# Two-layer modulated transformer with three attention branches and sixteen-expert mixture

A Trainium2 kernel in raw Bass, and a series of changes to it. Each change is traced through the code, then its result is given.

The kernel runs two layers on 512 tokens (256 latent, 256 context). Each layer computes modulation rows, projections, three attention branches, a gated merge, and a routed mixture of sixteen experts in which each token is sent to two of them. The sync engine streams weights into six `ring` slots, the tensor engine multiplies into eight PSUM banks, and the scalar and vector engines evacuate, normalise and route. The gpsimd queue stores modulation rows to `mod_d`, scatters token rows to `hs_d`, loads them per expert, stores expert outputs to `y_d` and gathers them back. Experts are processed in an order chosen at run time, with full or half row blocks and a conditional overflow loop for tokens beyond an expert's block. Every cross-engine order is a hand-written semaphore count, and the vector engine orders its own dependent instructions through `link`.

## The inputs

The reference program's inputs, by name, type and shape:

~~~text
x: float32 [1, 256, 1024]
c: float32 [1, 1024]
ctx: float32 [1, 256, 1024]
c_ctx: float32 [1024]
w_mod: float32 [2, 1024, 6144]
b_mod: float32 [2, 6144]
norm1: float32 [2, 1024]
norm2: float32 [2, 1024]
w_in: float32 [2, 1024, 6144]
q_norm_a: float32 [2, 64]
k_norm_a: float32 [2, 64]
sink_b: float32 [2, 8]
rpb_n: float32 [2, 8, 15, 31]
w_branch: float32 [2, 3, 512, 1024]
w_out: float32 [2, 1024, 1024]
w_router: float32 [1024, 16]
router_bias: float32 [16]
w_e_gate: float32 [2, 16, 1024, 512]
w_e_up: float32 [2, 16, 1024, 512]
w_e_down: float32 [2, 16, 512, 1024]
final_norm: float32 [1024]
~~~

## The kernel

This version passes the check below. Parts that the changes do not touch are left out, as marked.

~~~python
from contextlib import ExitStack
import concourse.bass as bass
from concourse import mybir
F32 = mybir.dt.float32
F16 = mybir.dt.float16
BF16 = mybir.dt.bfloat16
I32 = mybir.dt.int32
ALU = mybir.AluOpType
ACT = mybir.ActivationFunctionType
AX = mybir.AxisListType.X
P = 128
D = 1024
KD = D // P
L = 2
SEQ, CTX = 256, 256
NT = (SEQ + CTX) // P
NLAT = SEQ // P
DH = 64
H = 8
NB = 3
BW = H * DH
GRID_W = 64
CW = 512
NE = 16
NBIAS = 4
NPROB = 6
HALF = P // 2
HEAVY = (7, 2)
NG = 4
DFF = 512
CAP = P
PASS = NE * CAP
NMOD = 6 * D // CW
RING = (0, 1, 3, 4, 2, 5)
AHEAD = 3
H1_ROWS = (6, 7, 8, 9)
MOD_GAP = 8
MOD_BANK = (0, 1, 2, 3, 0, 1, 2, 3, 0, 1, 2, 3, 0, 4, 5, 0, 4, 5, 3, 4, 0, 1, 2, 3)
SLOTS = 6
UNIT = KD * CW
EPS = 1e-6
NEG = -1e30
A, B, N = range(NB)
Q_COL = (0, 768, 1536)
KV_COL = (512, 1280)
KN_COL, VN_COL, GATE_COL = 2048, 2560, 3072
T_IDENT = 0
T_ROPEC = T_IDENT + P
T_ROPES = T_ROPEC + NLAT * DH
T_IOTA = T_ROPES + NLAT * DH
T_RANK = T_IOTA + P
T_EBASE = T_RANK + NE
T_EPS = T_EBASE + NE
T_COLS = T_EPS + 1
M_BAND = 0
M_COLWIN = M_BAND + NLAT * CW
M_COLS = M_COLWIN + SEQ
H_PRE = 0
H_ONE = H_PRE + P
H_TOK = H_ONE + P
H_COLS = H_TOK + NT
def queries(l):
    return range(NT if l == 0 else NLAT)
def proj_units(l):
    nq = len(queries(l))
    return [("kvab", NT), ("qa", nq), ("qb", nq), ("kn", NT), ("vn", NT), ("qn", nq)]
def proj_jobs(l):
    return [(u, t) for u, n in proj_units(l) for t in range(n)]
def att_pairs(l):
    return [(b, t, j) for b in range(NB) for t in queries(l) for j in range(H // 2)]
def head(b, j, side):
    return 2 * j + side if b == N else 4 * side + j
NAT = [sum(sum(u != "vn" for u, _ in proj_jobs(x)) for x in range(l + 1)) for l in range(L)]
def biased(b, t):
    return b == B or (b == N and t < NLAT)
def merge_jobs(l):
    return [(n, half, t) for n in range(NB) for half in range(2) for t in queries(l)]
def before(jobs, l):
    return sum(len(jobs(x)) for x in range(l))
def full_rows(l, q):
    if q < 2:
        return True
    return q % 2 == 0 if l == 0 else q < 2 + HEAVY[l]
def first_row(l, q):
    return sum(CAP if full_rows(l, i) else HALF for i in range(q))
def fulls(n):
    return sum(full_rows(*divmod(i, NE)) for i in range(n))
def y_stores(l, q):
    return sum(1 if full_rows(*divmod(i, NE)) else 2 for i in range(NE * l + q + 1) if i % 2 == q % 2)
def stored_before(l, q):
    return y_stores(l, q) - (1 if full_rows(l, q) else 2)
def out_jobs(l):
    return [(t, half) for t in queries(l) for half in range(2)]
def plan_units():
    sections, landed, held = [], {}, {}
    total = [0] * SLOTS
    last = [None] * SLOTS
    def put(key, slot, dmas):
        order.append((key, slot, last[slot]))
        total[slot] += 16 * dmas
        landed[key] = (slot, total[slot])
        last[slot] = key
    for l in range(L):
        order = []
        names = [("mod", l, j) for j in range(MOD_GAP * l, NMOD)]
        names += [(u, l) for u, _ in proj_units(l)]
        names += [(x, l) for n in range(NB) for x in (f"wb{n}", f"g{n}0", f"g{n}1")] + [("wo0", l), ("wo1", l)]
        if l == 0:
            names += [("mod", 1, j) for j in range(MOD_GAP)]
        first = SLOTS - len(names) % SLOTS if l == 0 else 0
        for i, name in enumerate(names):
            put(name, RING[(first + i) % SLOTS], 2 if name[0] in ("kvab", "wb0", "wb1") else 1)
        sections.append(order)
        for s in range(SLOTS):
            held[l, s] = (last[s], total[s])
            total[s] += 16 * (NE // 2)
            last[s] = ("expert", l, s)
    return sections, landed, held
def build(nc, t_in, out):
    x, c, ctx_in, c_ctx = t_in["x"], t_in["c"], t_in["ctx"], t_in["c_ctx"]
    sections, landed, held = plan_units()
    mod_d = nc.dram_tensor("mod_d", [L, 2, 6 * D], F32, kind="Internal").ap()
    hs_d = [nc.dram_tensor(f"hs_d{l}", [first_row(l, NE) + (NT - 1) * PASS, D], F32, kind="Internal").ap() for l in range(L)]
    h2_d = [nc.dram_tensor(f"h2_d{l}", [len(queries(l)) * P, D], F32, kind="Internal").ap() for l in range(L)]
    y_d = [nc.dram_tensor(f"y_d{l}", [first_row(l, NE) + (NT - 1) * PASS, D], F32, kind="Internal").ap() for l in range(L)]
    with ExitStack() as es:
        def sb(name, shape, dt=F32):
            return es.enter_context(nc.sbuf_tensor(name + "_sb", shape, dt))
        def sem(name):
            return es.enter_context(nc.semaphore(name))
        ring = sb("ring", [P, SLOTS, KD, CW])
        X = sb("X", [P, NT, D])
        HT = sb("HT", [P, KD, NT * P])
        QR = sb("QR", [P, NB * 4 * NT * P])
        KR = sb("KR", [P, 6 * D])
        MB = sb("MB", [P, 4 * D])
        WK = sb("WK", [P, 2 * D])
# ... lines 138 to 167 left out
        bank = [es.enter_context(nc.psum_tensor(f"bank{i}", [P, CW], F32)) for i in range(8)]
        ident = tab[:, T_IDENT:T_IDENT + P]
        WR = [ring[:, s] for s in range(SLOTS)]
# ... lines 171 to 176 left out
        Y = KR[:, 0:4096].rearrange("p (t n) -> p t n", t=NT)
        gout = KR[:, 4096:6144].rearrange("p (s n) -> p s n", s=2)
        modb = MB[:, :].rearrange("p (s a n) -> p s a n", s=2, a=2)
        r_sc, r_sel, r_key, r_o1, r_o2, r_pos = (
            MB[:, NT * NE * i:NT * NE * (i + 1)].rearrange("p (t e) -> p t e", t=NT) for i in range(6))
        r_o12 = MB[:, NT * NE * 3:NT * NE * 5].rearrange("p (k t e) -> p k t e", k=2, t=NT)
        r_pair = MB[:, 512:512 + NT * NG * 6].rearrange("p (g k) -> p g k", k=6)
        r_g, r_gk = (MB[:, 640 + NT * NG * i:640 + NT * NG * (i + 1)].rearrange("p (t g) -> p t g", t=NT)
                     for i in range(2))
        r_num, r_base, r_light, r_move, r_row, r_rank = (MB[:, 1024 + NE * i:1040 + NE * i] for i in range(6))
        r_more = MB[:, 1280:1280 + NE * NE].rearrange("p (a b) -> p a b", a=NE)
        r_two = MB[:, 1536:1536 + 2 * NT * NE].rearrange("p (k t e) -> p k t e", k=2, t=NT)
        slotf = MB[:, 704:704 + 2 * NT].rearrange("p (k t) -> p k t", k=2)
        nat = [MB[:, 512 * i:512 * i + 512] for i in range(2)]
        hn_a, rope1, rope2, hsq = (MB[:, 512 * i:512 * i + 512] for i in range(2, 6))
        sbank = [bank[0], bank[1], bank[2], bank[7]]
# ... lines 193 to 195 left out
        PT = [WK[:, 1024 + 512 * i:1536 + 512 * i].rearrange("p (k q) -> p k q", k=4) for i in range(2)]
# ... lines 197 to 200 left out
                [QR[:, 4 * D:5 * D], QR[:, 5 * D:6 * D], KR[:, 0:D], KR[:, D:2 * D]]]
        bmod = [QR[0:2, CW * j:CW * j + CW] for j in range(NMOD)] +\
               [QR[0:2, 4 * D + CW * j:4 * D + CW * j + CW] for j in range(4)] +\
               [KR[0:2, CW * j:CW * j + CW] for j in range(4)] + [WK[0:2, CW * j:CW * j + CW] for j in range(4)]
        nrow = [[KR[0:2, 2 * D:3 * D], KR[0:2, 0:D]], [KR[0:2, 2 * D:3 * D]] * 2]
        mrow = [KR[0:2, c0:c0 + CW] for c0 in (3 * D, 3 * D + CW, D, D + CW)]
        crow = X[0:2, 3, :]
        h2n = [QR[:, D * t:D * t + D] for t in range(NT)]
        hg = [QR[:, D * i:D * i + D] for i in range(2)]
        hgT = [QR[:, 2 * D + D * i:3 * D + D * i].rearrange("p (k n) -> p k n", k=KD) for i in range(2)]
        esg = QR[:, 4096:4608]
        ea = QR[:, 4608:5120]
        eaT = QR[:, 5120:5632].rearrange("p (k n) -> p k n", k=4)
# ... lines 214 to 288 left out
        out_store = sem("out_store")
        sp = [{n: sem(f"sp{l}_{n}") for n in (
            "onehot", "idx_mm", "idx", "pad", "rows_in", "w_in", "hg_tr", "hgT", "up_mm", "silu", "a", "a_tr", "aT",
            "down_mm", "y", "stored", "step")} for l in range(L)]
        def releases(key):
            if key[0] == "mod":
                return mod_mm, NMOD * key[1] + key[2] + 1
            if key[0] == "expert":
                _, l, s = key
                done = (eg_mm, eu_mm, ed_mm)[s % 3]
                n = NE * l + NE - 1 + s // 3
                return done, n * (2 if s % 3 == 2 else 1)
            name, l = key
            if name in ("wo0", "wo1"):
                return out_mm, before(out_jobs, l) + len(out_jobs(l))
            if name.startswith("wb"):
                return branch_mm, before(merge_jobs, l) + (int(name[2]) + 1) * 2 * len(queries(l))
            if name.startswith("g"):
                n, half = int(name[1]), int(name[2])
                return gate_mm, before(merge_jobs, l) + (2 * n + half + 1) * len(queries(l))
            n = 0
            for u, tiles in proj_units(l):
                n += tiles
                if u == name:
                    return proj_mm, before(proj_jobs, l) + n
        block = es.enter_context(nc.Block())
        @block.sync
        def _(eng):
# ... lines 317 to 344 left out
            def expert_source(l, e, j):
                w = t_in[("w_e_gate", "w_e_up", "w_e_down")[j]]
                w = w[l, e] if isinstance(e, int) else w[l, bass.ds(e, 1)].rearrange("o k n -> (o k) n")
                return w.rearrange("(k p) n -> p k n", p=P)
            def load_expert(l, q, e, j):
                slot = 3 * (q % 2) + j
                if q < 2:
                    eng.wait_ge(*releases(held[l, slot][0]))
                else:
                    n = NE * l + q - 1
                    eng.wait_ge((eg_mm, eu_mm, ed_mm)[j], n * (2 if j == 2 else 1))
                dst = wdown[slot] if j == 2 else WR[slot]
                eng.dma_start(dst, expert_source(l, e, j)).then_inc(w_in_slot[slot], 16)
            def load_bias(l, n):
                t, h = divmod(n, H)
                for half in range(2):
                    r = 2 * t + half
                    dst = bias[n % NBIAS][GRID_W * half:GRID_W * half + GRID_W].rearrange("c (i k) -> c i k", i=4)
                    eng.dma_start(dst, t_in["rpb"][l, h, 7 - r:11 - r].rearrange("i c k -> c i k"))\
                        .then_inc(bias_in[n % NBIAS], 16)
            def load_biases(l):
                pairs = att_pairs(l)
                first = before(att_pairs, l) + pairs.index((N, 0, 0))
                eng.wait_ge(nat_copied, NAT[l])
                for n in range(NLAT * H):
                    if n >= NBIAS:
                        eng.wait_ge(nm_ready, 2 * first + n - NBIAS + 1)
                    load_bias(l, n)
            for l in range(L):
                for i, (key, slot, prev) in enumerate(sections[l]):
                    if prev == ("wb0", l):
                        load_biases(l)
                    if l == 0 and i == 1:
                        eng.wait_ge(c_in, 32)
                        eng.wait_ge(tab_in, 16)
                    if l == 0 and AHEAD <= i < NMOD:
                        eng.wait_ge(mod_mm, i - AHEAD + 1)
                    if key == ("qa", 1):
                        for t in range(NT):
                            eng.wait_ge(ygat_in[t], 32)
                    load(key, slot, prev)
                for q, j in ((0, 0), (0, 1), (1, 0), (1, 1), (0, 2)):
                    load_expert(l, q, q, j)
# ... lines 388 to 395 left out
                load_expert(l, NE - 1, here, 2)
                eng.wait_ge(flag_ready, l + 1)
                most = eng.value_load(flag[0:1, 0:1], min_val=0, max_val=NT * P)
                with eng.If(most > CAP):
                    q = sp[l]
                    for i in range(2):
                        eng.wait_ge(y_out[i], 16 * y_stores(l, NE - 2 + i))
                    with eng.Fori(0, NT - 1) as r:
                        with eng.Fori(0, NE) as e:
# ... lines 405 to 412 left out
        def _(eng):
            dma = eng.dma_start
            def load_bmod(l, dst, first):
                n = dst.shape[-1]
                dma(dst, t_in["b_mod"][l, CW * first:CW * first + n].unsqueeze(0).broadcast_to([2, n]))\
                    .then_inc(bmod_in[l], 16)
            def load_norm(l, i):
                dma(nrow[l][i], t_in[("norm1", "norm2")[i]][l].unsqueeze(0).broadcast_to([2, D]))\
                    .then_inc(bmod_in[l], 16)
            def store_mod(l, j):
                i = NMOD * l + j
                eng.wait_ge(mod_row, i + 1)
                dma(mod_d[l, :, CW * j:CW * j + CW], mrow[i % (2 if l else 4)]).then_inc(mod_store[i % 4], 16)
            def mod_stored(count):
                for i in range(4):
                    eng.wait_ge(mod_store[i], 4 * count)
            def load_modb(l, first):
                for s in range(2):
                    for a, part in ((0, first + 1), (1, first)):
                        dma(modb[:, s, a], mod_d[l, s, part * D:(part + 1) * D].unsqueeze(0).broadcast_to([P, D]))\
                            .then_inc(modb_in, 16)
# ... lines 434 to 436 left out
            for j in range(NMOD):
                store_mod(0, j)
                if j == 3:
                    mod_stored(4)
                    eng.wait_ge(sq_done, NT)
                    load_modb(0, 0)
            dma(masks[:, :], t_in["masks"]).then_inc(const_in, 16)
            dma(tabh[:, :], t_in["tabh"]).then_inc(const_in, 16)
            dma(sink[:, :, :], t_in["sink_b"].unsqueeze(0).broadcast_to([P, L, H])).then_inc(const_in, 16)
            dma(rbias[:, :], t_in["router_bias"].unsqueeze(0).broadcast_to([P, NE])).then_inc(const_in, 16)
            dma(wr[:, :, :], t_in["w_router"].rearrange("(k p) e -> p k e", p=P)).then_inc(const_in, 16)
            def load_gout(l, part):
                for s in range(2):
                    dma(gout[:, s], mod_d[l, s, part * D:(part + 1) * D].unsqueeze(0).broadcast_to([P, D]))\
                        .then_inc(gout_in, 16)
            for l in range(L):
                nq = len(queries(l))
                M0, M = before(att_pairs, l), len(att_pairs(l))
                for i, name in enumerate(("q_norm_a", "k_norm_a")):
                    dma(gq[:, i], t_in[name][l].unsqueeze(0).broadcast_to([P, DH])).then_inc(gq_in, 16)
                if l == 0:
                    eng.wait_ge(const_in, 80)
                eng.wait_ge(nat_copied, NAT[l])
                some = t_in["x"][:, 0:HALF].broadcast_to([first_row(l, NE) // HALF, HALF, D])
                dma(hs_d[l][0:first_row(l, NE)].rearrange("(c p) d -> c p d", p=HALF), some).then_inc(rows_set, 16)
                for n in range(NLAT * H):
                    i = n % NBIAS
                    eng.wait_ge(bias_in[i], 32 * ((l * NLAT * H + n) // NBIAS + 1))
                    eng.tensor_tensor(bias[i], bias[i], masks[:, M_COLWIN:M_COLWIN + SEQ],
                                      ALU.add).then_inc(bias_ready, 1)
                eng.wait_ge(pv_mm, M0 + M)
# ... lines 468 to 475 left out
                for t in range(nq):
                    eng.wait_ge(hn_ready, NT * (2 * l + 1) + t + 1)
                    dma(h2_d[l][P * t:P * t + P], h2n[t]).then_inc(h2_store[t % 2], 16)
                eng.wait_ge(x_att, before(out_jobs, l) + 2 * nq)
                load_gout(l, 5)
                if l == 0:
                    store_mod(1, 0)
                for i in range(2):
                    eng.wait_ge(h2_store[i], 8 * (NT * l + nq))
                eng.wait_ge(rows_set, 16 * (l + 1))
                eng.wait_ge(slot_ready, l + 1)
                for t in range(nq):
# ... lines 488 to 490 left out
                eng.wait_ge(rows_put, 32 * (NT * l + nq))
                def load_rows(q):
                    n = NE * l + q
                    rows = CAP if full_rows(l, q) else HALF
                    if n >= 2:
                        eng.wait_ge(hg_tr, n - 1)
                    dma(hg[q % 2][0:rows], hs_d[l][first_row(l, q):first_row(l, q) + rows]).then_inc(hg_in[q % 2], 16)
                load_rows(0)
                load_rows(1)
                if l == 0:
                    for j in range(1, 5):
                        store_mod(1, j)
                    load_norm(1, 1)
                    for j in range(5, MOD_GAP):
                        store_mod(1, j)
                    eng.wait_ge(flag_ready, 1)
                    load_bmod(1, WK[0:2, 0:2 * D], MOD_GAP)
                    load_modb(1, 0)
                for q in range(NE):
                    if q + 2 < NE:
                        load_rows(q + 2)
                    n = NE * l + q
                    eng.wait_ge(yd_lo, n + 1)
                    eng.wait_ge(yd_hi, fulls(n + 1))
                    if full_rows(l, q):
                        dma(y_d[l][first_row(l, q):first_row(l, q) + CAP], yd[q % 2]).then_inc(y_out[q % 2], 16)
                    else:
                        for half in range(2):
                            rows = slice(first_row(l, q), first_row(l, q) + HALF)
                            dma(y_d[l][rows, CW * half:CW * half + CW],
                                yd[q % 2][HALF * half:HALF * half + HALF, 0:CW]).then_inc(y_out[q % 2], 16)
                for i in range(2):
                    eng.wait_ge(y_out[i], 16 * y_stores(l, NE - 2 + i))
                def gather_outputs(table):
                    for t in range(nq):
                        for k in range(2):
                            eng.indirect_dma_start(ygat[t][k], None, table,
                                                   bass.IndirectOffsetOnAxis(ap=slot_i[:, k, t:t + 1], axis=0))\
                                .then_inc(ygat_in[t], 16)
                eng.wait_ge(flag_ready, l + 1)
                most = eng.value_load(flag[0:1, 0:1], min_val=0, max_val=NT * P)
                with eng.If(most > CAP):
                    q = sp[l]
                    with eng.Fori(0, NT - 1) as r:
                        with eng.Fori(0, NE) as e:
                            n = r * NE + e
                            eng.wait_ge(q["idx"], n + 1)
                            eng.tensor_tensor(sp_pad[:, :], rbias[:, 0:1], rbias[:, 0:1], ALU.add).then_inc(q["pad"], 1)
                            eng.indirect_dma_start(hg[0], None, h2_d[l],
                                                   bass.IndirectOffsetOnAxis(ap=sp_idx[:, 0:1], axis=0))\
                                .then_inc(q["rows_in"], 16)
                            eng.wait_ge(q["pad"], n + 1)
                            eng.wait_ge(q["y"], n + 1)
                            row = r * PASS + e * CAP + first_row(l, NE)
                            dma(y_d[l][bass.ds(row, CAP)], yd[0]).then_inc(q["stored"], 16)
                            eng.wait_ge(q["stored"], 16 * (n + 1))
                    gather_outputs(y_d[l])
                with eng.If(most <= CAP):
                    gather_outputs(y_d[l][0:first_row(l, NE)])
                if l == 0:
                    for j in range(MOD_GAP, NMOD):
                        store_mod(1, j)
            dma(modb[:, 0, 0], t_in["final_norm"].unsqueeze(0).broadcast_to([P, D])).then_inc(const_in, 16)
            for t in range(NLAT):
                eng.wait_ge(hn_ready, NT * 3 + NLAT + t + 1)
                dma(out[0, P * t:P * t + P], hn[t % 2]).then_inc(out_store, 16)
            eng.wait_ge(out_store, 16 * NLAT)
        @block.scalar
        def _(eng):
            act = eng.activation
            eng.dma_start(crow[0:1], c).then_inc(c_in, 16)
            eng.dma_start(crow[1:2], c_ctx.unsqueeze(0)).then_inc(c_in, 16)
            eng.dma_start(tab[:, :], t_in["tab"]).then_inc(tab_in, 16)
            eng.wait_ge(cT_mm, 1)
            act(cT[:, :, :].rearrange("p k s -> p (k s)"), bank[7][:, 0:2 * KD], ACT.Silu).then_inc(cT_ready, 1)
            for t in range(NLAT):
                eng.dma_start(X[:, t], x[0, P * t:P * t + P]).then_inc(x_in, 16)
# ... lines 568 to 570 left out
            def norm_root(t, squares):
                nonlocal n_norm
                act(squares[t], X[:, t], ACT.Square, accum_out=ssq[:, t:t + 1]).then_inc(sq_done, 1)
                n_norm += 1
                eng.wait_ge(sq_done, n_norm)
                act(rms[:, t:t + 1], ssq[:, t:t + 1], ACT.Sqrt, bias=tab[:, T_EPS:T_EPS + 1], scale=1.0 / D)\
                    .then_inc(rms_done, 1)
            def copy_h(n, t):
                eng.wait_ge(h_tr, n + 1)
                for g in range(2):
                    src = bank[4 + 2 * (t % 2) + g][:, :].rearrange("p (k q) -> p k q", k=4)
                    act(HT[:, 4 * g:4 * g + 4, P * t:P * t + P], src, ACT.Copy).then_inc(h_copied, 1)
            n_sq = 0
            n_nat = 0
            n_v = 0
            for l in range(L):
# ... lines 587 to 598 left out
                for i in range(4):
                    eng.wait_ge(mod_store[i], 4 * NMOD * (l + 1))
                jobs = proj_jobs(l)
                late = []
# ... lines 603 to 683 left out
                for t in range(nq):
                    eng.wait_ge(y_tr, (NT * l) + t + 1)
                    for g in range(2):
                        src = bank[4 + 2 * (t % 2) + g][:, :].rearrange("p (k q) -> p k q", k=4)
                        act(HT[:, 4 * g:4 * g + 4, P * t:P * t + P], src, ACT.Copy).then_inc(y_copied, 1)
                for t in range(nq):
                    eng.wait_ge(x_att, before(out_jobs, l) + 2 * (t + 1))
# ... lines 691 to 697 left out
                def copy_hgT(q):
# ... lines 699 to 706 left out
                    else:
                        src = bank[6][:, :].rearrange("p (k q) -> p k q", k=KD)
                        act(hgT[q % 2][:, :, 0:HALF], src, ACT.Copy).then_inc(hgT_copied, 1)
                def silu(q):
                    n = NE * l + q
# ... lines 712 to 716 left out
                    else:
                        act(esg[0:HALF], bank[0][HALF:P, :], ACT.Silu).then_inc(silu_done, 1)
                def store_hi(q):
                    n = NE * l + q
                    if full_rows(l, q):
                        eng.wait_ge(ed_mm, 2 * n + 2)
                        if n >= 2:
                            eng.wait_ge(y_out[q % 2], 16 * stored_before(l, q))
                        act(yd[q % 2][:, CW:D], bank[5][:, :], ACT.Copy).then_inc(yd_hi, 1)
                copy_hgT(0)
                silu(0)
# ... lines 728 to 733 left out
                store_hi(NE - 1)
                eng.wait_ge(flag_ready, l + 1)
                most = eng.value_load(flag[0:1, 0:1], min_val=0, max_val=NT * P)
                with eng.If(most > CAP):
                    q = sp[l]
                    for i in range(2):
                        eng.wait_ge(y_out[i], 16 * y_stores(l, NE - 2 + i))
                    with eng.Fori(0, (NT - 1) * NE) as n:
                        eng.wait_ge(q["hg_tr"], n + 1)
# ... lines 743 to 751 left out
        def _(eng):
            tt, ts, stt = eng.tensor_tensor, eng.tensor_scalar, eng.scalar_tensor_tensor
            steps = [0]
            def link(ins):
                ins.then_inc(dve_step, 1)
                steps[0] += 1
                eng.wait_ge(dve_step, steps[0])
            def mod_rows(i):
                l, j = divmod(i, NMOD)
                if j == 0:
                    eng.wait_ge(bmod_in[l], 16 * 3)
                if i == NMOD + MOD_GAP:
                    eng.wait_ge(bmod_in[l], 16 * 5)
                eng.wait_ge(mod_mm, i + 1)
                n = 2 if l else 4
                if i >= n:
                    eng.wait_ge(mod_store[(i - n) % 4], 16 * ((i - n) // 4 + 1))
                row, b, made = mrow[i % n], bmod[i], bank[MOD_BANK[i]][0:2, :]
                part, half = divmod(j, 2)
                if part in (1, 4):
                    link(tt(row, made, b, ALU.add))
                    stt(row, row, 1.0, nrow[l][part // 4][:, CW * half:CW * half + CW], ALU.add, ALU.mult)\
                        .then_inc(mod_row, 1)
                else:
                    tt(row, made, b, ALU.add).then_inc(mod_row, 1)
            n_hn = 0
            n_norm = 0
            def inverse_root(t):
                nonlocal n_norm
                n_norm += 1
                eng.wait_ge(rms_done, n_norm)
                link(eng.reciprocal(rstd[:, t:t + 1], rms[:, t:t + 1]))
# ... lines 784 to 801 left out
            for l in range(L):
                nq = len(queries(l))
                eng.wait_ge(gq_in, 32 * (l + 1))
                def heads(v, k):
                    return v.rearrange("p (h d) -> p h d", h=k)
                def normed(pb, k, gain, scale_in_root):
# ... lines 808 to 810 left out
                    if scale_in_root:
                        ts(hss[:, 0:k], hss[:, 0:k], DH * EPS, None, ALU.add).then_inc(hms_done, 1)
                    else:
                        ts(hss[:, 0:k], hss[:, 0:k], 1.0 / DH, EPS, ALU.mult, ALU.add).then_inc(hms_done, 1)
                    n_hsq += 1
                    eng.wait_ge(hrt_done, n_hsq)
# ... lines 817 to 833 left out
                def pair_view(v, source):
                    if source:
                        return v.rearrange("p (g j d) -> p g j d", g=2, j=4)
                    return v.rearrange("p (j g d) -> p g j d", g=2, j=4)
                def same_view(v, source):
                    return v
# ... lines 840 to 884 left out
                for s in range(M + 1):
                    if s < M:
# ... lines 887 to 891 left out
                        for side in range(2):
# ... lines 893 to 911 left out
                            link(eng.tensor_tensor_reduce(out=dst[:, k], in0=bk[:, k], in1=add, scale=1.0,
                                                          scalar=start, op0=ALU.add, op1=ALU.max, accum_out=m1))
                            ts(nm, m1, -1.0, None, ALU.mult).then_inc(nm_ready, 1)
                    d = s - 1
                    if 0 <= d < M:
# ... lines 917 to 938 left out
                for i, (t, half) in enumerate(out_jobs(l)):
# ... lines 940 to 944 left out
                    link(tt(made, made, gout[:, s, cols], ALU.mult))
                    tt(X[:, t, cols], X[:, t, cols], made, ALU.add).then_inc(x_att, 1)
                    if half == 1:
                        if t == 0:
# ... lines 949 to 951 left out
                def bc(v, k):
                    return v.unsqueeze(2).broadcast_to([P, nq, k])
                R = [P, nq, NE]
# ... lines 955 to 972 left out
                def per_group(v):
                    return v.rearrange("p t g -> p (t g)").unsqueeze(2).broadcast_to([P, nq * NG, NG])
# ... lines 975 to 988 left out
                def per_expert(v):
                    return v.unsqueeze(1).broadcast_to(R)
                ebase = tab[:, T_EBASE:T_EBASE + NE]
                first = bank[1][:, 0:nq * NE].rearrange("p (t e) -> p t e", t=nq)
                held_by = bank[1][:, nq * NE:nq * NE + NE]
                free = NE - 2
                more, rank_of = r_more[:, 0:free, 0:free], r_rank[:, 2:NE]
                square = [P, free, free]
                eng.tensor_copy(r_base[:, 0:2], ebase[:, 0:2])
                ts(r_light[:, 0:2], ebase[:, 0:2], 0.0, None, ALU.mult)
                eng.wait_ge(pos_mm, l + 1)
                link(stt(r_num, held_by, float(NE), tab[:, T_RANK:T_RANK + NE], ALU.mult, ALU.add))
                link(tt(more, r_num[:, 2:NE].unsqueeze(1).broadcast_to(square),
                        r_num[:, 2:NE].unsqueeze(2).broadcast_to(square), ALU.is_gt))
                link(eng.tensor_reduce(rank_of, more, AX, ALU.add))
                ts(r_light[:, 2:NE], rank_of, float(HEAVY[l]), None, ALU.is_ge)
                if l == 0:
                    pair = CAP + HALF
                    link(ts(r_base[:, 2:NE], rank_of, float(pair), 2.0 * CAP, ALU.mult, ALU.add))
                    link(stt(r_base[:, 2:NE], r_light[:, 2:NE], float(CAP - HEAVY[l] * pair), r_base[:, 2:NE],
                             ALU.mult, ALU.add))
                else:
                    ts(r_base[:, 2:NE], rank_of, float(CAP), 2.0 * CAP, ALU.mult, ALU.add)
                    link(ts(r_row[:, 2:NE], rank_of, float(HALF), 2.0 * CAP + HALF * HEAVY[l], ALU.mult, ALU.add))
                    link(tt(r_base[:, 2:NE], r_base[:, 2:NE], r_row[:, 2:NE], ALU.min))
                link(stt(pos, first, float(HALF), per_expert(r_light), ALU.is_ge, ALU.mult))
                link(stt(posm[:, 0:nq], pos, float(CAP - HALF), first, ALU.mult, ALU.add))
                if l == 0:
                    link(ts(r_row[:, 2:NE], rank_of, 2.0 * CAP, 2.0 * CAP, ALU.mult, ALU.add))
                    stt(r_row[:, 2:NE], r_light[:, 2:NE], -float((2 * HEAVY[l] - 1) * CAP), r_row[:, 2:NE],
                        ALU.mult, ALU.add)
                else:
                    ts(r_row[:, 2:NE], rank_of, float(CAP), 2.0 * CAP, ALU.mult, ALU.add)
                stt(r_move, ebase, float(first_row(l, NE) - PASS), r_base, ALU.add, ALU.subtract)
                link(ts(pos, posm[:, 0:nq], float(CAP), None, ALU.is_ge))
                for r in range(2, NT):
                    link(stt(pos, posm[:, 0:nq], float(CAP * r), pos, ALU.is_ge, ALU.add))
                v = r_key[:, 0:nq]
                link(stt(v, pos, float(PASS - CAP), posm[:, 0:nq], ALU.mult, ALU.add))
                link(stt(pos, pos, 0.5, per_expert(r_move), ALU.is_ge, ALU.mult))
                link(tt(v, v, pos, ALU.add))
                link(tt(v, v, per_expert(r_base), ALU.add))
                pick = [P, 2, nq, NE]
                link(tt(r_two[:, :, 0:nq], v.unsqueeze(1).broadcast_to(pick), r_o12[:, :, 0:nq], ALU.mult))
                link(eng.tensor_reduce(slotf[:, :, 0:nq], r_two[:, :, 0:nq], AX, ALU.add))
                eng.tensor_copy(slot_i[:, :, 0:nq], slotf[:, :, 0:nq]).then_inc(slot_ready, 1)
                link(tt(more, r_row[:, 2:NE].unsqueeze(1).broadcast_to(square),
                        ebase[:, 2:NE].unsqueeze(2).broadcast_to(square), ALU.is_equal))
                link(tt(more, more, ebase[:, 2:NE].unsqueeze(1).broadcast_to(square), ALU.mult))
                link(eng.tensor_reduce(r_num[:, 2:NE], more, AX, ALU.add))
                ts(order[:, 2:NE], r_num[:, 2:NE], 1.0 / CAP, None, ALU.mult).then_inc(order_ready, 1)
                link(stt(r_light, r_light, float(CAP - HALF), held_by, ALU.mult, ALU.add))
                link(eng.tensor_reduce(cnt[:, :], r_light, AX, ALU.max))
# ... lines 1042 to 1048 left out
                link(tt(r_w[:, 0:nq], r_w[:, 0:nq], bc(m2, 2), ALU.mult))
                eng.tensor_copy(flag[:, :], cnt[:, :]).then_inc(flag_ready, 1)
                iota = tab[:, T_IOTA:T_IOTA + P]
                if l == 0:
                    for i in range(1, MOD_GAP):
                        mod_rows(NMOD + i)
                def gated(q):
# ... lines 1056 to 1062 left out
                    else:
                        tt(ea[0:HALF], esg[0:HALF], bank[0][0:HALF, :], ALU.mult).then_inc(ea_ready, 1)
                def store_lo(q):
                    n = NE * l + q
                    eng.wait_ge(ed_mm, 2 * n + (1 if full_rows(l, q) else 2))
                    if n >= 2:
                        eng.wait_ge(y_out[q % 2], 16 * stored_before(l, q))
                    eng.tensor_copy(yd[q % 2][:, 0:CW], bank[4][:, :]).then_inc(yd_lo, 1)
                def copy_eaT(q):
                    n = NE * l + q
                    rows = P if full_rows(l, q) else HALF
                    eng.wait_ge(ea_tr, n + 1)
                    eng.tensor_copy(eaT[:, :, 0:rows], bank[2][:, 0:4 * rows].rearrange("p (k q) -> p k q", k=4))\
                        .then_inc(eaT_copied, 1)
# ... lines 1077 to 1082 left out
                store_lo(NE - 1)
                eng.wait_ge(flag_ready, l + 1)
                most = eng.value_load(flag[0:1, 0:1], min_val=0, max_val=NT * P)
                with eng.If(most > CAP):
                    q = sp[l]
                    for i in range(2):
                        eng.wait_ge(y_out[i], 16 * y_stores(l, NE - 2 + i))
                    with eng.Fori(0, NT - 1) as r:
                        ts(posm[:, 0:nq], posm[:, 0:nq], -float(CAP), None, ALU.add).then_inc(q["step"], 1)
                        with eng.Fori(0, NE) as e:
                            n = r * NE + e
                            eng.wait_ge(q["step"], r + 1)
                            for t in range(nq):
                                ins = ts(sp_oh[:, t], iota, posm[:, t, bass.ds(e, 1)], None, ALU.is_equal)
# ... lines 1097 to 1105 left out
                            eng.tensor_copy(yd[0][:, 0:CW], bank[4][:, :])
                            eng.tensor_copy(yd[0][:, CW:D], bank[5][:, :]).then_inc(q["y"], 1)
                            eng.wait_ge(q["stored"], 16 * n + 16)
                eng.wait_ge(gout_in, 32 * (2 * l + 2))
                def add_experts(t):
                    eng.wait_ge(ygat_in[t], 32 * (l + 1))
                    y0, y1 = ygat[t]
                    link(ts(y0, y0, r_w[:, t, 0:1], None, ALU.mult))
                    link(stt(y0, y1, r_w[:, t, 1:2], y0, ALU.mult, ALU.add))
                    link(tt(y0, y0, gout[:, 0 if t < NLAT else 1], ALU.mult))
                    tt(X[:, t], X[:, t], y0, ALU.add).then_inc(x_moe, 1)
                    eng.wait_ge(x_moe, NT * l + t + 1)
# ... lines 1118 to 1134 left out
            for t in range(NLAT):
                inverse_root(t)
                stt(hn[t], X[:, t], rstd[:, t:t + 1], modb[:, 0, 0], ALU.mult, ALU.mult).then_inc(hn_ready, 1)
        @block.tensor
        def _(eng):
            mm = eng.matmul
            def arrived(key):
                slot, n = landed[key]
                eng.wait_ge(w_in_slot[slot], n)
                return slot
# ... lines 1145 to 1152 left out
            def transposes(src, dst, count):
                for k in range(count):
                    ins = mm(dst[:, P * k:P * k + P], src[:, P * k:P * k + P], ident,
                             start=True, stop=True, is_transpose=True)
                return ins
# ... lines 1158 to 1165 left out
                n_h += 1
            def modulation(i):
                slot, use = arrived(("mod", *divmod(i, NMOD))), MOD_BANK[i]
                before_it = [k for k in range(i) if MOD_BANK[k] == use]
                if before_it:
                    eng.wait_ge(mod_row, before_it[-1] + 1)
                for k in range(KD):
                    ins = mm(bank[use][0:2, :], cT[:, k, :], WR[slot][:, k], start=(k == 0), stop=(k == KD - 1))
                ins.then_inc(mod_mm, 1)
            for i in range(NMOD):
                modulation(i)
                if i - 2 in H1_ROWS:
                    transpose_h(H1_ROWS.index(i - 2))
            for t in range(NT):
                if H1_ROWS[t] + 2 >= NMOD:
                    transpose_h(t)
            n_nat, n_v, n_all_att = 0, 0, 0
            for l in range(L):
# ... lines 1184 to 1190 left out
                def transpose_nat(u):
                    nonlocal n_nat
                    eng.wait_ge(nat_ready, n_nat + 1)
                    if n_nat - n_nat0 >= 2:
                        eng.wait_ge(nat_copied, n_nat - 1)
                    transposes(nat[n_nat % 2], bank[4 + n_nat % 2], 2 if u == "kvab" else 4).then_inc(nat_tr, 1)
                    n_nat += 1
                for j, (u, t) in enumerate(jobs):
                    slot = arrived((u, l))
                    if j < NT:
# ... lines 1201 to 1205 left out
                        eng.wait_ge(h_copied, 2 * (NT * 2 * l + t + 1))
                        eng.wait_ge(mod_row, NMOD * (l + 1) - 3 + j)
                    if j >= 4:
                        past = jobs[:j - 3]
# ... lines 1210 to 1289 left out
                def router(t):
                    eng.wait_ge(h_copied, 2 * (NT * (2 * l + 1) + t + 1))
                    for k in range(KD):
                        ins = mm(bank[3][:, NE * t:NE * t + NE], HT[:, k, P * t:P * t + P], wr[:, k],
                                 start=(k == 0), stop=(k == KD - 1))
                    return ins
# ... lines 1296 to 1329 left out
                def copies(n):
                    return n + fulls(n)
                def rows_of(src, q, dst, count):
                    if full_rows(l, q):
                        return transposes(src, dst, count)
                    for k in range(count):
                        ins = mm(dst[:, HALF * k:HALF * k + HALF], src[0:HALF, P * k:P * k + P],
                                 ident[0:HALF, 0:HALF], start=True, stop=True, is_transpose=True)
                    return ins
                def transpose_rows(q):
                    n = NE * l + q
                    eng.wait_ge(hg_in[q % 2], 16 * (n // 2 + 1))
                    if n:
                        eng.wait_ge(hgT_copied, copies(n))
# ... lines 1344 to 1349 left out
                def weights(q, j):
                    slot = 3 * (q % 2) + j
                    eng.wait_ge(w_in_slot[slot], base[slot] + 16 * (q // 2 + 1))
                    return slot
                def up_gate(q):
# ... lines 1355 to 1360 left out
                    if full_rows(l, q):
                        for k in range(KD):
                            ins = mm(bank[0][:, :], hgT[q % 2][:, k], WR[gate][:, k], start=(k == 0),
                                     stop=(k == KD - 1))
                        ins.then_inc(eg_mm, 1)
                        up = weights(q, 1)
                        if q == 0:
                            eng.wait_ge(flag_ready, l + 1)
                        for k in range(KD):
                            ins = mm(bank[1][:, :], hgT[q % 2][:, k], WR[up][:, k], start=(k == 0),
                                     stop=(k == KD - 1))
                        ins.then_inc(eu_mm, 1)
                        return
                    up = weights(q, 1)
# ... lines 1375 to 1401 left out
                def transpose_a(q):
                    n = NE * l + q
                    eng.wait_ge(ea_ready, n + 1)
                    if n:
                        eng.wait_ge(eaT_copied, n)
                    rows_of(ea, q, bank[2], 4).then_inc(ea_tr, 1)
# ... lines 1408 to 1417 left out
                down(NE - 1)
                eng.wait_ge(flag_ready, l + 1)
                most = eng.value_load(flag[0:1, 0:1], min_val=0, max_val=NT * P)
                with eng.If(most > CAP):
                    q = sp[l]
                    for i in range(2):
                        eng.wait_ge(y_out[i], 16 * y_stores(l, NE - 2 + i))
                    with eng.Fori(0, (NT - 1) * NE) as n:
                        eng.wait_ge(q["onehot"], n + 1)
# ... lines 1427 to 1453 left out
def tables():
# ... lines 1455 to 1474 left out
    masks[:, M_COLWIN:M_COLWIN + SEQ] = np.tile(win, (1, 4))
# ... lines 1476 to 1484 left out
def kernel(**inputs):
# ... lines 1486 to 1494 left out
    t_in = {k: nc.dram_tensor(k, v.shape, mybir.dt.from_np(v.dtype), kind="ExternalInput").ap()
            for k, v in arrays.items()}
    out = nc.dram_tensor("out", (1, SEQ, D), F32, kind="ExternalOutput").ap()
# ... lines 1498 to 1500 left out
~~~

## The check

Each version is built for the chip and then run in the instruction-level simulator with its race detector on. The run must end, and the outputs must be finite and agree with the reference within bounds. A version can fail by a data race (a PSUM bank conflict among them), a semaphore race, a deadlock, NaN or inf, wrong values, a read of memory that it has not written, or a refusal by the build. The simulator fills memory that was never written with NaN and refuses most reads of bytes that still belong to an earlier tile.

## Change 1, to the kernel above

~~~diff
--- before.py
+++ after.py
@@ -120,9 +120,9 @@
     x, c, ctx_in, c_ctx = t_in["x"], t_in["c"], t_in["ctx"], t_in["c_ctx"]
     sections, landed, held = plan_units()
     mod_d = nc.dram_tensor("mod_d", [L, 2, 6 * D], F32, kind="Internal").ap()
-    hs_d = [nc.dram_tensor(f"hs_d{l}", [first_row(l, NE) + (NT - 1) * PASS, D], F32, kind="Internal").ap() for l in range(L)]
+    hs_d = [nc.dram_tensor(f"hs_d{l}", [NT * NE * CAP, D], F32, kind="Internal").ap() for l in range(L)]
     h2_d = [nc.dram_tensor(f"h2_d{l}", [len(queries(l)) * P, D], F32, kind="Internal").ap() for l in range(L)]
-    y_d = [nc.dram_tensor(f"y_d{l}", [first_row(l, NE) + (NT - 1) * PASS, D], F32, kind="Internal").ap() for l in range(L)]
+    y_d = [nc.dram_tensor(f"y_d{l}", [NT * NE * CAP, D], F32, kind="Internal").ap() for l in range(L)]
     with ExitStack() as es:
         def sb(name, shape, dt=F32):
             return es.enter_context(nc.sbuf_tensor(name + "_sb", shape, dt))
@@ -541,12 +541,12 @@
                                 .then_inc(q["rows_in"], 16)
                             eng.wait_ge(q["pad"], n + 1)
                             eng.wait_ge(q["y"], n + 1)
-                            row = r * PASS + e * CAP + first_row(l, NE)
+                            row = r * PASS + e * CAP + PASS
                             dma(y_d[l][bass.ds(row, CAP)], yd[0]).then_inc(q["stored"], 16)
                             eng.wait_ge(q["stored"], 16 * (n + 1))
                     gather_outputs(y_d[l])
                 with eng.If(most <= CAP):
-                    gather_outputs(y_d[l][0:first_row(l, NE)])
+                    gather_outputs(y_d[l][0:PASS])
                 if l == 0:
                     for j in range(MOD_GAP, NMOD):
                         store_mod(1, j)
@@ -1019,7 +1019,7 @@
                         ALU.mult, ALU.add)
                 else:
                     ts(r_row[:, 2:NE], rank_of, float(CAP), 2.0 * CAP, ALU.mult, ALU.add)
-                stt(r_move, ebase, float(first_row(l, NE) - PASS), r_base, ALU.add, ALU.subtract)
+                tt(r_move, ebase, r_base, ALU.subtract)
                 link(ts(pos, posm[:, 0:nq], float(CAP), None, ALU.is_ge))
                 for r in range(2, NT):
                     link(stt(pos, posm[:, 0:nq], float(CAP * r), pos, ALU.is_ge, ALU.add))
~~~

The change enlarges `hs_d` and `y_d` to `NT * NE * CAP` rows and starts the overflow passes at row `PASS` instead of `first_row(l, NE)`, in the store, the gather bound and `r_move`. Two things are to be checked: whether the rows computed through `r_move` equal the overflow rows stored to `y_d`, and whether `gather_outputs(y_d[l][0:PASS])` fetches only rows already written.

`v` is `posm` plus the pass count times `PASS - CAP`, plus `r_move` where that count is at least 0.5, plus `r_base`. With `r_move` equal to `ebase - r_base`, the two `r_base` terms cancel. A token of pass p ≥ 1 gets row `posm` - 128p + 2048p + `ebase`. The store at trip r = p - 1 begins at `r * PASS + e * CAP + PASS`, which is 2048p + 128e. `order` divides `ebase` by `CAP` to name an expert, so `ebase` is 128e and the rows agree. The last block ends at 4096 + 1920 + 2048 + 128 = 8192, the new height.

`cnt` is the largest `held_by`, with 64 added for a light expert. When `most <= CAP`, a light expert holds at most 64 tokens and another at most 128, so no index leaves its expert's block. The blocks end at `first_row(l, NE)`, 1600 in layer 0 and 1280 in layer 1. All were stored, and both `y_out` counts are awaited before the gather. `PASS` is 2048, so the slice contains these rows, and no index names the unwritten ones.

Verdict: it passes the check.

Result: the version passed the check.

## Change 2, to the kernel above

~~~diff
--- before.py
+++ after.py
@@ -505,10 +505,12 @@
                         store_mod(1, j)
                     eng.wait_ge(flag_ready, 1)
                     load_bmod(1, WK[0:2, 0:2 * D], MOD_GAP)
+                    mod_stored(NMOD + MOD_GAP)
                     load_modb(1, 0)
+                load_rows(2)
                 for q in range(NE):
-                    if q + 2 < NE:
-                        load_rows(q + 2)
+                    if q + 3 < NE:
+                        load_rows(q + 3)
                     n = NE * l + q
                     eng.wait_ge(yd_lo, n + 1)
                     eng.wait_ge(yd_hi, fulls(n + 1))
~~~

The change issues each `load_rows` call after the first three one expert earlier and adds `mod_stored(NMOD + MOD_GAP)` before `load_modb(1, 0)`. Two things are to be checked: whether `hg_tr` can reach the count `load_rows(q + 3)` awaits before the output of expert `q` is stored, and whether every `mod_store` semaphore can reach its awaited count at that point.

`load_rows(q + 3)` has n = 16l + q + 3 and awaits `hg_tr` at 16l + q + 2, which is the transpose of rows q + 1. Those rows sat in `hg[(q + 3) % 2]`, the buffer being refilled, so the wait protects the right bytes. Their load is already issued: rows 0, 1 and 2 go before the loop, and later ones two trips earlier. `transpose_rows(q + 1)` also awaits `hgT_copied` through expert q. The store waits on the expert path, in `store_lo` and `store_hi`, use `stored_before`, so evacuating expert q needs stores only through expert q - 2. The store of q - 2 was issued two trips before, so the count can be reached without the store of q.

`mod_stored(NMOD + MOD_GAP)` awaits 4 * 20 = 80 on each of four semaphores. Store i adds 16 to `mod_store[i % 4]`. By that line the queue has issued i = 0 to 11, then 12, then 13 to 16, then 17 to 19. That is twenty stores, five per semaphore, and 5 * 16 = 80. The call stands under `l == 0`, so it is made once.

Verdict: it passes the check.

Result: the version passed the check.

## Change 3, to the kernel above

~~~diff
--- before.py
+++ after.py
@@ -204,6 +204,7 @@
                [KR[0:2, CW * j:CW * j + CW] for j in range(4)] + [WK[0:2, CW * j:CW * j + CW] for j in range(4)]
         nrow = [[KR[0:2, 2 * D:3 * D], KR[0:2, 0:D]], [KR[0:2, 2 * D:3 * D]] * 2]
         mrow = [KR[0:2, c0:c0 + CW] for c0 in (3 * D, 3 * D + CW, D, D + CW)]
+        mrow1 = [HT[0:2, j, :] for j in range(MOD_GAP)] + [mrow[j % 2] for j in range(MOD_GAP, NMOD)]
         crow = X[0:2, 3, :]
         h2n = [QR[:, D * t:D * t + D] for t in range(NT)]
         hg = [QR[:, D * i:D * i + D] for i in range(2)]
@@ -292,7 +293,7 @@
             "down_mm", "y", "stored", "step")} for l in range(L)]
         def releases(key):
             if key[0] == "mod":
-                return mod_mm, NMOD * key[1] + key[2] + 1
+                return mod_mm, 2 * (NMOD * key[1] + key[2] + 1)
             if key[0] == "expert":
                 _, l, s = key
                 done = (eg_mm, eu_mm, ed_mm)[s % 3]
@@ -378,7 +379,7 @@
                         eng.wait_ge(c_in, 32)
                         eng.wait_ge(tab_in, 16)
                     if l == 0 and AHEAD <= i < NMOD:
-                        eng.wait_ge(mod_mm, i - AHEAD + 1)
+                        eng.wait_ge(mod_mm, 2 * (i - AHEAD + 1))
                     if key == ("qa", 1):
                         for t in range(NT):
                             eng.wait_ge(ygat_in[t], 32)
@@ -422,7 +423,7 @@
             def store_mod(l, j):
                 i = NMOD * l + j
                 eng.wait_ge(mod_row, i + 1)
-                dma(mod_d[l, :, CW * j:CW * j + CW], mrow[i % (2 if l else 4)]).then_inc(mod_store[i % 4], 16)
+                dma(mod_d[l, :, CW * j:CW * j + CW], mrow1[j] if l else mrow[j % 4]).then_inc(mod_store[i % 4], 16)
             def mod_stored(count):
                 for i in range(4):
                     eng.wait_ge(mod_store[i], 4 * count)
@@ -762,18 +763,20 @@
                     eng.wait_ge(bmod_in[l], 16 * 3)
                 if i == NMOD + MOD_GAP:
                     eng.wait_ge(bmod_in[l], 16 * 5)
-                eng.wait_ge(mod_mm, i + 1)
-                n = 2 if l else 4
-                if i >= n:
-                    eng.wait_ge(mod_store[(i - n) % 4], 16 * ((i - n) // 4 + 1))
-                row, b, made = mrow[i % n], bmod[i], bank[MOD_BANK[i]][0:2, :]
+                eng.wait_ge(mod_mm, 2 * (i + 1))
+                last_use = i - 4 if l == 0 else i - 2 if j >= MOD_GAP + 2 else -1
+                if last_use >= 0:
+                    eng.wait_ge(mod_store[last_use % 4], 16 * (last_use // 4 + 1))
+                row, b = mrow1[j] if l else mrow[j % 4], bmod[i]
+                made = [bank[MOD_BANK[i]][HALF * side:HALF * side + 2, :] for side in range(2)]
                 part, half = divmod(j, 2)
+                link(tt(row, made[1], b, ALU.add))
                 if part in (1, 4):
-                    link(tt(row, made, b, ALU.add))
+                    link(tt(row, row, made[0], ALU.add))
                     stt(row, row, 1.0, nrow[l][part // 4][:, CW * half:CW * half + CW], ALU.add, ALU.mult)\
                         .then_inc(mod_row, 1)
                 else:
-                    tt(row, made, b, ALU.add).then_inc(mod_row, 1)
+                    tt(row, row, made[0], ALU.add).then_inc(mod_row, 1)
             n_hn = 0
             n_norm = 0
             def inverse_root(t):
@@ -1169,9 +1172,12 @@
                 before_it = [k for k in range(i) if MOD_BANK[k] == use]
                 if before_it:
                     eng.wait_ge(mod_row, before_it[-1] + 1)
-                for k in range(KD):
-                    ins = mm(bank[use][0:2, :], cT[:, k, :], WR[slot][:, k], start=(k == 0), stop=(k == KD - 1))
-                ins.then_inc(mod_mm, 1)
+                for k in range(KD // 2):
+                    for side in range(2):
+                        ins = mm(bank[use][HALF * side:HALF * side + 2, :], cT[:, KD // 2 * side + k, :],
+                                 WR[slot][:, KD // 2 * side + k], start=(k == 0), stop=(k == KD // 2 - 1))
+                        if k == KD // 2 - 1:
+                            ins.then_inc(mod_mm, 1)
             for i in range(NMOD):
                 modulation(i)
                 if i - 2 in H1_ROWS:
~~~

The change splits each modulation sum over two partition ranges of one bank, doubles the `mod_mm` counts, and keeps the first `MOD_GAP` layer-1 rows in `HT` through `mrow1`. Two things are to be checked: whether `load_modb(1, 0)` reads `mod_d` only after the stores it depends on have landed, and whether `HT[0:2]` is free from each row's write until its store completes.

`load_modb(1, 0)` reads parts 1 and 0 of `mod_d[1]`, which `store_mod(1, 0)` to `store_mod(1, 3)` write as i = 12 to 15. Those stores bring `mod_store[0]` to `mod_store[3]` to 64 each. On the gpsimd queue the stores await `mod_row`, which says that a row buffer is filled, and the only earlier `mod_stored` call printed asks for 16. The remaining link was the vector engine's wait for the store two rows back: row 17 needed store 15. Now `last_use` is -1 for every layer-1 row with `j < MOD_GAP + 2`, so rows 12 to 19 await no store. The highest count awaited by then is the scalar engine's `4 * NMOD * (l + 1)` = 48.

The Trainium skill, "DMA: Bandwidth & Descriptors", states that two DMAs on one queue are not ordered by it and that a dependent read needs the completion semaphore. The first read, part 1, covers store 14, whose 64 on `mod_store[2]` nobody had awaited.

In `HT` each of the eight rows has its own middle index, so none overwrites another's pending store. The race is on `mod_d`.

Verdict: it fails with a data race.

Result: the version failed with a data race.

~~~text
RaceCondition: Single-core race (core 0)
READ(mod_d) without proper synchronization with prior op WRITE(mod_d) that updates mod_store2 to 64, but this READ only waited on mod_store2 >= 48. Both are SDMA packets (numbered per (queue, engine) ring, over the whole run, in the order their producers registered them): prior is packets on SWDGE queue 0 (qPoolDynamic) engines 0,1,2,3,4,5,6,7,8,9,10,11,12,13,14,15 (#54 on engine 0); current is packets on SWDGE queue 0 (qPoolDynamic) engines 0,1,2,3,4,5,6,7,8,9,10,11,12,13,14,15 (#62 on engine 0): the two DMAs spray these bytes over their engines differently (or the simulator does not know whi [cut]
[cut]
~~~

## Change 4, on top of change 1

~~~diff
--- before.py
+++ after.py
@@ -81,8 +81,6 @@
     if q < 2:
         return True
     return q % 2 == 0 if l == 0 else q < 2 + HEAVY[l]
-def first_row(l, q):
-    return sum(CAP if full_rows(l, i) else HALF for i in range(q))
 def fulls(n):
     return sum(full_rows(*divmod(i, NE)) for i in range(n))
 def y_stores(l, q):
@@ -183,7 +181,7 @@
         r_pair = MB[:, 512:512 + NT * NG * 6].rearrange("p (g k) -> p g k", k=6)
         r_g, r_gk = (MB[:, 640 + NT * NG * i:640 + NT * NG * (i + 1)].rearrange("p (t g) -> p t g", t=NT)
                      for i in range(2))
-        r_num, r_base, r_light, r_move, r_row, r_rank = (MB[:, 1024 + NE * i:1040 + NE * i] for i in range(6))
+        r_num, r_base, r_light, r_move = (MB[:, 1024 + NE * i:1040 + NE * i] for i in range(4))
         r_more = MB[:, 1280:1280 + NE * NE].rearrange("p (a b) -> p a b", a=NE)
         r_two = MB[:, 1536:1536 + 2 * NT * NE].rearrange("p (k t e) -> p k t e", k=2, t=NT)
         slotf = MB[:, 704:704 + 2 * NT].rearrange("p (k t) -> p k t", k=2)
@@ -457,8 +455,8 @@
                 if l == 0:
                     eng.wait_ge(const_in, 80)
                 eng.wait_ge(nat_copied, NAT[l])
-                some = t_in["x"][:, 0:HALF].broadcast_to([first_row(l, NE) // HALF, HALF, D])
-                dma(hs_d[l][0:first_row(l, NE)].rearrange("(c p) d -> c p d", p=HALF), some).then_inc(rows_set, 16)
+                some = t_in["x"].broadcast_to([PASS // SEQ, SEQ, D])
+                dma(hs_d[l][0:PASS].rearrange("(c p) d -> c p d", p=SEQ), some).then_inc(rows_set, 16)
                 for n in range(NLAT * H):
                     i = n % NBIAS
                     eng.wait_ge(bias_in[i], 32 * ((l * NLAT * H + n) // NBIAS + 1))
@@ -494,7 +492,7 @@
                     rows = CAP if full_rows(l, q) else HALF
                     if n >= 2:
                         eng.wait_ge(hg_tr, n - 1)
-                    dma(hg[q % 2][0:rows], hs_d[l][first_row(l, q):first_row(l, q) + rows]).then_inc(hg_in[q % 2], 16)
+                    dma(hg[q % 2][0:rows], hs_d[l][CAP * q:CAP * q + rows]).then_inc(hg_in[q % 2], 16)
                 load_rows(0)
                 load_rows(1)
                 if l == 0:
@@ -513,11 +511,10 @@
                     eng.wait_ge(yd_lo, n + 1)
                     eng.wait_ge(yd_hi, fulls(n + 1))
                     if full_rows(l, q):
-                        dma(y_d[l][first_row(l, q):first_row(l, q) + CAP], yd[q % 2]).then_inc(y_out[q % 2], 16)
+                        dma(y_d[l][CAP * q:CAP * q + CAP], yd[q % 2]).then_inc(y_out[q % 2], 16)
                     else:
                         for half in range(2):
-                            rows = slice(first_row(l, q), first_row(l, q) + HALF)
-                            dma(y_d[l][rows, CW * half:CW * half + CW],
+                            dma(y_d[l][CAP * q:CAP * q + HALF, CW * half:CW * half + CW],
                                 yd[q % 2][HALF * half:HALF * half + HALF, 0:CW]).then_inc(y_out[q % 2], 16)
                 for i in range(2):
                     eng.wait_ge(y_out[i], 16 * y_stores(l, NE - 2 + i))
@@ -992,7 +989,7 @@
                 first = bank[1][:, 0:nq * NE].rearrange("p (t e) -> p t e", t=nq)
                 held_by = bank[1][:, nq * NE:nq * NE + NE]
                 free = NE - 2
-                more, rank_of = r_more[:, 0:free, 0:free], r_rank[:, 2:NE]
+                more, rank_of = r_more[:, 0:free, 0:free], r_move[:, 2:NE]
                 square = [P, free, free]
                 eng.tensor_copy(r_base[:, 0:2], ebase[:, 0:2])
                 ts(r_light[:, 0:2], ebase[:, 0:2], 0.0, None, ALU.mult)
@@ -1002,23 +999,13 @@
                         r_num[:, 2:NE].unsqueeze(2).broadcast_to(square), ALU.is_gt))
                 link(eng.tensor_reduce(rank_of, more, AX, ALU.add))
                 ts(r_light[:, 2:NE], rank_of, float(HEAVY[l]), None, ALU.is_ge)
+                step = 2 if l == 0 else 1
+                link(ts(r_base[:, 2:NE], rank_of, float(step * CAP), 2.0 * CAP, ALU.mult, ALU.add))
                 if l == 0:
-                    pair = CAP + HALF
-                    link(ts(r_base[:, 2:NE], rank_of, float(pair), 2.0 * CAP, ALU.mult, ALU.add))
-                    link(stt(r_base[:, 2:NE], r_light[:, 2:NE], float(CAP - HEAVY[l] * pair), r_base[:, 2:NE],
+                    link(stt(r_base[:, 2:NE], r_light[:, 2:NE], -float((2 * HEAVY[l] - 1) * CAP), r_base[:, 2:NE],
                              ALU.mult, ALU.add))
-                else:
-                    ts(r_base[:, 2:NE], rank_of, float(CAP), 2.0 * CAP, ALU.mult, ALU.add)
-                    link(ts(r_row[:, 2:NE], rank_of, float(HALF), 2.0 * CAP + HALF * HEAVY[l], ALU.mult, ALU.add))
-                    link(tt(r_base[:, 2:NE], r_base[:, 2:NE], r_row[:, 2:NE], ALU.min))
                 link(stt(pos, first, float(HALF), per_expert(r_light), ALU.is_ge, ALU.mult))
                 link(stt(posm[:, 0:nq], pos, float(CAP - HALF), first, ALU.mult, ALU.add))
-                if l == 0:
-                    link(ts(r_row[:, 2:NE], rank_of, 2.0 * CAP, 2.0 * CAP, ALU.mult, ALU.add))
-                    stt(r_row[:, 2:NE], r_light[:, 2:NE], -float((2 * HEAVY[l] - 1) * CAP), r_row[:, 2:NE],
-                        ALU.mult, ALU.add)
-                else:
-                    ts(r_row[:, 2:NE], rank_of, float(CAP), 2.0 * CAP, ALU.mult, ALU.add)
                 tt(r_move, ebase, r_base, ALU.subtract)
                 link(ts(pos, posm[:, 0:nq], float(CAP), None, ALU.is_ge))
                 for r in range(2, NT):
@@ -1032,7 +1019,7 @@
                 link(tt(r_two[:, :, 0:nq], v.unsqueeze(1).broadcast_to(pick), r_o12[:, :, 0:nq], ALU.mult))
                 link(eng.tensor_reduce(slotf[:, :, 0:nq], r_two[:, :, 0:nq], AX, ALU.add))
                 eng.tensor_copy(slot_i[:, :, 0:nq], slotf[:, :, 0:nq]).then_inc(slot_ready, 1)
-                link(tt(more, r_row[:, 2:NE].unsqueeze(1).broadcast_to(square),
+                link(tt(more, r_base[:, 2:NE].unsqueeze(1).broadcast_to(square),
                         ebase[:, 2:NE].unsqueeze(2).broadcast_to(square), ALU.is_equal))
                 link(tt(more, more, ebase[:, 2:NE].unsqueeze(1).broadcast_to(square), ALU.mult))
                 link(eng.tensor_reduce(r_num[:, 2:NE], more, AX, ALU.add))
@@ -1364,8 +1351,6 @@
                                      stop=(k == KD - 1))
                         ins.then_inc(eg_mm, 1)
                         up = weights(q, 1)
-                        if q == 0:
-                            eng.wait_ge(flag_ready, l + 1)
                         for k in range(KD):
                             ins = mm(bank[1][:, :], hgT[q % 2][:, k], WR[up][:, k], start=(k == 0),
                                      stop=(k == KD - 1))
~~~

The change gives every expert `CAP` rows in `hs_d` and `y_d`, drops `first_row`, `r_row` and `r_rank`, and removes the `flag_ready` wait in `up_gate`. Two things are to be checked: whether `up_gate(0)` writes `bank[1]` only after the vector engine's last read of `held_by`, and whether `r_base` is right both for the token slots and for `order`.

After `slot_ready` the vector engine runs two `tt` on `more`, a `tensor_reduce`, the `ts` into `order`, and then `link(stt(r_light, r_light, float(CAP - HALF), held_by, ALU.mult, ALU.add))`. `held_by` lies in `bank[1]`, and `flag_ready` follows that read. Take layer 1. Expert 0 is a full one, so `up_gate(0)` writes all of `bank[1]` on 128 partitions. Its rows come through `slot_ready`, `rows_put` and `hg_in`. Its up weights come from `load_expert(l, 0, 0, 1)`, which uses the fixed expert number and awaits only `releases`. This route ties the tensor engine to the vector queue as far as the `slot_i` copy, five instructions before the read. The deleted `flag_ready` wait was what covered the rest.

`r_base` is consistent. In layer 0, ranks 0 to 6 give 256 to 1792 in steps of 256, and ranks 7 to 13 give 384 to 1920. In layer 1 the blocks are 256 to 1920 in steps of 128. These equal `CAP * q`, so slots and `order` agree.

The Trainium skill, "PSUM — Partial Sum Buffer", makes simultaneous access to one bank and quadrant an error whatever the columns, so the write and the `held_by` read collide.

Verdict: it fails with a data race.

Result: the version failed with a data race.

~~~text
PsumBankConflict: PSUM bank conflict (core 0): PE WRITE(bank1) and the earlier DVE READ(bank1) both use PSUM bank 1, partitions 0-31, and nothing orders them: the earlier instruction is DVE instruction #1131 and engine PE is only synchronized with DVE instructions through #1126. Two engines may not access one 2048-byte PSUM bank within the same 32-partition quadrant at the same time, reads included and whether or not their bytes overlap (here partitions 0-127 on DVE and 0-127 on PE): the bank is one single-ported RAM per partition and the hardware does not arbitrate. On trn2 the NEFF runs to completion and NRT reports TRAINIUM_NC_ERROR_TYPE_PSUM_COLLISION (NRT_EXEC_COMPLETED_WITH_ERR, code 1004), a colliding read can return corrupted data and a colliding Activation or DVE write is mostly dropped; measured for every pairing of a PE write, an Activation read or write and a DVE read or write in one block, clean across quadrants and across banks. Order the two with a semaphore wait, or put them on different banks. (neuron-cc's scheduler fences such pairs, in a pass concourse does not run; Tile serializes the accesses to each PSUM bank.)
[cut]
~~~

## Change 5, to the kernel above

~~~diff
--- before.py
+++ after.py
@@ -1169,9 +1169,12 @@
                 before_it = [k for k in range(i) if MOD_BANK[k] == use]
                 if before_it:
                     eng.wait_ge(mod_row, before_it[-1] + 1)
-                for k in range(KD):
-                    ins = mm(bank[use][0:2, :], cT[:, k, :], WR[slot][:, k], start=(k == 0), stop=(k == KD - 1))
-                ins.then_inc(mod_mm, 1)
+                for k in range(KD // 2):
+                    for side in range(2):
+                        ins = mm(bank[use][HALF * side:HALF * side + 2, :], cT[:, KD // 2 * side + k, :],
+                                 WR[slot][:, KD // 2 * side + k], start=(k == 0), stop=(k == KD // 2 - 1))
+                        if k == KD // 2 - 1:
+                            ins.then_inc(mod_mm, 1)
             for i in range(NMOD):
                 modulation(i)
                 if i - 2 in H1_ROWS:
~~~

The change splits the matmuls of `modulation` into two accumulation groups, at partitions 0 and `HALF` of one bank, each of which increments `mod_mm`. Two things are to be checked: whether `bank[MOD_BANK[i]][0:2, :]`, as `mod_rows` reads it, holds the sum over all `KD` blocks, and whether a `mod_mm` count of `i + 1` means that `modulation(i)` has finished.

The side-0 group accumulates blocks 0 to 3 into partitions 0 and 1, and the side-1 group accumulates blocks 4 to 7 into partitions 64 and 65. `mod_rows` still takes `bank[MOD_BANK[i]][0:2, :]` and adds the bias to it. The view therefore holds half of the sum, and blocks 4 to 7 are read by nobody. That is a wrong value, but a finite one, which only the comparison of outputs at the end would show.

Each `modulation` now adds 2 to `mod_mm`, while `mod_rows(i)` still waits for `i + 1`. Row 0 passes at count 1, when side 0 of unit 0 is done. Row 1 waits for 2, and both of those increments come from `modulation(0)`. `MOD_BANK[1]` is 1, and its writer is `modulation(1)`, whose first matmul stands after both increments in the tensor engine's order and also needs its own weight load. Row 1 has no other wait in `mod_rows`, so the vector engine can read `bank[1][0:2, :]` before anything has been written there. This read comes long before the outputs are compared, so it is the fault met first.

Verdict: it reads memory that it has not written, or goes out of bounds.

Result: the version read memory that it had not written, or went out of bounds.

~~~text
RuntimeError: Attempt to read data for psum tensor bank1 (id: 2) accessed memory that's uninitialized
~~~
